# A change to a kernel

A Trainium2 kernel in Tile. Each change is traced through the code before it is run; then its result is given, and at the end why.

## The inputs

From the reference program:

~~~python
D_MODEL = 1024
BATCH = 1
SEQ = 1024
DEPTH = 1
RET_HEADS = 4
RET_DK = 128
RET_DV = 256
RET_CHUNK = 128
GLA_HEADS = 4
GLA_DK = 128
GLA_DV = 256
GLA_RANK = 16
GLA_TAU = 16.0
GLA_LOG_GATE_MIN = -1.0
GLA_CHUNK = 64
SWA_Q_HEADS = 16
SWA_KV_HEADS = 4
SWA_HEAD_DIM = 64
SWA_WINDOW = 128
N_BRANCH = 3
BRANCH_WIDTH = RET_HEADS * RET_DV
D_FF = -(-8 * D_MODEL // (3 * 256)) * 256
NORM_EPS = 1e-6
GN_EPS = 1e-5
IN_SPLITS = (
    RET_HEADS * RET_DK, RET_HEADS * RET_DK, RET_HEADS * RET_DV, RET_HEADS * RET_DV,
    GLA_HEADS * GLA_DK, GLA_HEADS * GLA_DK, GLA_HEADS * GLA_DV, GLA_HEADS * GLA_DV, GLA_RANK,
    SWA_Q_HEADS * SWA_HEAD_DIM, SWA_KV_HEADS * SWA_HEAD_DIM, SWA_KV_HEADS * SWA_HEAD_DIM,
    N_BRANCH * D_MODEL,
)
D_IN = sum(IN_SPLITS)
kernel_name = "hybrid_retnet_gla_swa_gated_block"
_drawn_inputs = setup_inputs
def setup_inputs(seed: int = 0) -> dict:
    key = jax.random.key(seed)
    ks = jax.random.split(key, 17)
    f32 = jnp.float32
    def nrm(k, shape, scale):
        return jax.random.normal(k, shape, f32) * scale
    def gain(k, n):
        return 1.0 + nrm(k, (DEPTH, n), 0.05)
    return {
        'x': nrm(ks[0], (BATCH, SEQ, D_MODEL), 1.0),
        'norm_mix_pre': gain(ks[1], D_MODEL),
        'norm_mix_post': gain(ks[2], D_MODEL),
        'w_in': nrm(ks[3], (DEPTH, D_MODEL, D_IN), D_MODEL ** -0.5),
        'ret_norm_w': gain(ks[4], RET_HEADS * RET_DV),
        'ret_norm_b': nrm(ks[5], (DEPTH, RET_HEADS * RET_DV), 0.02),
        'gla_w_alpha2': nrm(ks[6], (DEPTH, GLA_RANK, GLA_HEADS * GLA_DK), GLA_RANK ** -0.5),
        'gla_b_alpha': nrm(ks[7], (DEPTH, GLA_HEADS * GLA_DK), 0.1),
        'gla_norm_w': gain(ks[8], GLA_HEADS * GLA_DV),
        'attn_sinks': nrm(ks[9], (DEPTH, SWA_Q_HEADS), 0.5),
        'w_branch': nrm(ks[10], (DEPTH, N_BRANCH, BRANCH_WIDTH, D_MODEL), BRANCH_WIDTH ** -0.5),
        'w_out': nrm(ks[11], (DEPTH, D_MODEL, D_MODEL), D_MODEL ** -0.5),
        'norm_ffn_pre': gain(ks[12], D_MODEL),
        'norm_ffn_post': gain(ks[13], D_MODEL),
        'ffn_w_gate': nrm(ks[14], (DEPTH, D_MODEL, D_FF), D_MODEL ** -0.5),
        'ffn_w_up': nrm(ks[15], (DEPTH, D_MODEL, D_FF), D_MODEL ** -0.5),
        'ffn_w_down': nrm(ks[16], (DEPTH, D_FF, D_MODEL), D_FF ** -0.5),
    }
def setup_inputs(seed=0):
    import zlib
    import numpy as np
    out = dict(_drawn_inputs(seed))
    spreads = {}
    factors = {'ret_norm_b': 4.897, 'attn_sinks': 3.247}
    for name, (base, spread) in spreads.items():
        noise = np.random.default_rng([zlib.crc32(name.encode()), seed]).standard_normal(out[name].shape)
        drawn = base * np.exp(spread * noise) if base else spread * noise
        out[name] = __import__('jax').numpy.asarray(drawn.astype(out[name].dtype))
    for name, factor in factors.items():
        out[name] = (out[name] * factor).astype(out[name].dtype)
    return out
~~~

## The kernel

This version passes the check below. Parts that the changes do not touch are left out, as marked.

~~~python
from contextlib import ExitStack
import numpy as np
import concourse.bass as bass
import concourse.tile as tile
from concourse import mybir
from concourse._compat import with_exitstack
F32 = mybir.dt.float32
F32R = mybir.dt.float32r
AF = mybir.ActivationFunctionType
ALU = mybir.AluOpType
PSUM = bass.MemoryType.PSUM
DRAM = bass.MemoryType.DRAM
P = 128
S = 1024
D = 1024
NT = S // P
NK = D // P
H = 4
DK = 128
DV = 256
RANK = 16
W = 128
HQ = 16
HKV = 4
DH = 64
DFF = 2816
NF = DFF // P
MID = 64
EPS = 1e-6
GN_EPS = 1e-5
BIG = 1e30
TH = 512
NB = 18
ND = 45
RQ, RK, RV, RG = 0, 512, 1024, 2048
# ... lines 36 to 61 stand in the diff
    const = ctx.enter_context(tc.tile_pool(name="const", bufs=1))
    small = ctx.enter_context(tc.tile_pool(name="small", bufs=4))
    bp = ctx.enter_context(tc.tile_pool(name="bp", bufs=NB))
    dp = ctx.enter_context(tc.tile_pool(name="dp", bufs=ND))
    dram = ctx.enter_context(tc.tile_pool(name="dram", bufs=1, space=DRAM))
    psp = ctx.enter_context(tc.tile_pool(name="psp", bufs=8, space=PSUM))
    uid = [0]
    def nid():
        uid[0] += 1
        return uid[0]
    def bt(n, dt=F32):
        return bp.tile([P, TH], dt, name=f"{n}_{nid()}", tag="b")
    def br_(n):
        return bt(n, F32R)
    def dt_(n, dt=F32):
        return dp.tile([P, 1024], dt, name=f"{n}_{nid()}", tag="d")
    def bpair(n):
        t = dt_(n, F32R)
        return t[:, :TH], t[:, TH:]
    halves = lambda ap: [ap[:, ch * TH:(ch + 1) * TH] for ch in range(2)]
    def bank(n):
        return psp.tile([P, TH], F32, name=f"{n}_{nid()}", tag="ps")
    def raw_tile():
        return dt_("raw")
    def wt_pair():
        return dt_("wh", F32R), dt_("wl", F32R)
    def sm(n, cols):
        return small.tile([P, cols], F32, name=f"{n}_{nid()}", tag=n)
    def split(hi, lo, src, eng=None):
# ... lines 91 to 100 stand in the diff
        r = sm("rstd", 8)[:, :n]
        po.tensor_scalar(out=r, in0=ms, scalar1=eps, scalar2=None, op0=ALU.add)
        po.tensor_tensor(out=r, in0=r, in1=mhalf[:, :n], op=ALU.pow)
        return r
    def load_fm(wmat, c0):
        raw = raw_tile()
        sp.dma_start(out=raw.rearrange("p (k c) -> p k c", k=NK),
                     in_=wmat[:, c0:c0 + P].rearrange("(k p) c -> p k c", p=P))
        wh, wl = wt_pair()
        split(wh, wl, raw, lo_eng[0])
        return [(wh[:, k * P:(k + 1) * P], wl[:, k * P:(k + 1) * P]) for k in range(NK)]
    def load_tm(wmat, c0):
        res = []
        for half in range(2):
            raw = raw_tile()
            sp.dma_start(out=raw.rearrange("p (k c) -> p k c", k=4),
                         in_=wmat[half * 512:(half + 1) * 512, c0:c0 + 256].rearrange("(k p) c -> p k c", p=P))
            wh, wl = wt_pair()
# ... lines 119 to 121 left out
    def load_sv():
        res = []
        for k0, kn in ((0, 3), (3, 3), (6, 2)):
            raw = raw_tile()
# ... lines 126 to 129 left out
            wh, wl = wt_pair()
            split(wh[:, :kn * NSV], wl[:, :kn * NSV], raw[:, :kn * NSV], po)
            res += [(wh[:, k * NSV:(k + 1) * NSV], wl[:, k * NSV:(k + 1) * NSV]) for k in range(kn)]
        return res
    def load_row(wmat, r0):
        raw = raw_tile()
        sp.dma_start(out=raw, in_=wmat[r0:r0 + P, :])
        res = []
        for ch in range(2):
            a, b = bpair("row")
            split(a, b, raw[:, ch * TH:(ch + 1) * TH])
            res.append((a, b))
        return res
# ... lines 143 to 164 stand in the diff
        assert plan[i] == spec, (plan[i], spec)
        while len(ready) < len(plan) and sum(pairs[s[0]] for s in plan[i:len(ready) + 1]) <= 3:
            kind, m, c0 = plan[len(ready)]
            ready.append(load_sv() if kind == "sv" else (load_fm if kind == "fm" else load_tm)(mats[m], c0))
        at[0] += 1
        ws, ready[i] = ready[i], None
        return ws
    def proj_fm(ws, xs, ths=(0, 1)):
        ps = [bank("pf") for _ in ths]
        last = len(ws) - 1
        for k, ((wh, wl), x2) in enumerate(zip(ws, xs)):
            for p_, th in zip(ps, ths):
                pe.matmul(p_, lhsT=wh, rhs=x2[th][0], start=(k == 0), stop=False)
                pe.matmul(p_, lhsT=wh, rhs=x2[th][1], start=False, stop=False)
            for p_, th in zip(ps, ths):
                pe.matmul(p_, lhsT=wl, rhs=x2[th][0], start=False, stop=(k == last))
        return ps
    def proj_steps(spec, xs, done):
        ws = take(*spec)
        ps = [bank("pf"), bank("pf")]
        for k, ((wh, wl), x2) in enumerate(zip(ws, xs)):
# ... lines 186 to 194 left out
    def run(gen):
        for _ in gen:
            pass
    def mm3(ps, lhs, rhs, start, stop):
        (lh, ll), (rh, rl) = lhs, rhs
        pe.matmul(ps, lhsT=lh, rhs=rh, start=start, stop=False)
        pe.matmul(ps, lhsT=lh, rhs=rl, start=False, stop=False)
        pe.matmul(ps, lhsT=ll, rhs=rh, start=False, stop=stop)
    def proj_tm(ws, xs, th, j, ps):
        t = slice(j * P, (j + 1) * P)
        for k in range(NK):
            hi, lo = xs[k][th]
            mm3(ps, (hi[:, t], lo[:, t]), ws[k], k == 0, k == NK - 1)
    def rows_mm(lhs, rhs, apart=False):
        ps = [bank("pr"), bank("pr")]
# ... lines 210 to 222 left out
    sp.dma_start(out=ident, in_=cst_in[:, C_ID:C_ID + P])
    po.memset(mhalf, -0.5)
    xT = [[None, None] for _ in range(NK)]
# ... lines 226 to 263 left out
    def swa_values(*ts):
        pss = [bank("sv") for _ in ts]
        for k in range(NK):
            for t, ps in zip(ts, pss):
                hi, lo = (z[:, (t % 4) * P:(t % 4 + 1) * P] for z in xT[k][t // 4])
                mm3(ps[:, :NSV], (hi, lo), wsv[k], k == 0, k == NK - 1)
        for t, ps in zip(ts, pss):
            if t % 2 == 0:
                v2 = dt_("vhl", F32R)
                vhl.extend(v2[:, i * TH:(i + 1) * TH].rearrange("p (g c) -> p g c", g=HKV) for i in range(2))
            v = vhl[t]
            split(v[:, :, :DH], v[:, :, DH:], ps[:, :HKV * DH].rearrange("p (g c) -> p g c", g=HKV))
            ve.tensor_copy(out=ga[:, t, :], in_=ps[:, HKV * DH:NSV])
    xns = first_norm(0)
    first_transposes(0, xns)
    wsv = take("sv", "in", 0)
    xns = first_norm(1)
    swa_values(0, 1)
    swa_values(2)
# ... lines 283 to 295 stand in the diff
            for half in range(2):
                a = slice(half * DH, (half + 1) * DH)
                o = slice((1 - half) * DH, (2 - half) * DH)
                kh, kl = dt_("skh", F32R), dt_("skl", F32R)
                for th in range(2):
                    t = slice(th * TH, (th + 1) * TH)
                    split(kh[a, t], kl[a, t], ps[th][a, :])
                ve.tensor_copy(out=kh[o], in_=kh[a])
                ve.tensor_copy(out=kl[o], in_=kl[a])
                keys[kt * 2 + half] = (kh, kl)
        return proj_steps(("fm", "in", SK + kt * P), xT, done)
# ... lines 307 to 317 left out
        return proj_steps(("fm", "in", SQ + (2 * g + ct) * P), xT, done)
    def swa_scores(i):
# ... lines 320 to 327 left out
        bias = biases[g]
# ... lines 329 to 334 left out
        for pr in range(2):
# ... lines 336 to 352 left out
        ve.tensor_tensor(out=es, in0=nm, in1=snk[:, g * 4:g * 4 + 4], op=ALU.add)
        se.activation(out=es, in_=es, func=AF.Exp)
# ... lines 355 to 358 left out
        ve.tensor_tensor(out=es, in0=es, in1=rs, op=ALU.add)
        ve.reciprocal(out=rs, in_=es)
# ... lines 361 to 375 left out
    def swa_out(i, pts):
        g, n = divmod(i, NT)
        ps = bank("so")
# ... lines 379 to 384 left out
        p4 = ps.rearrange("p (i e t) -> p i e t", i=2, e=2)
        for e in range(2):
            dst = oo[0][e * DH:(e + 1) * DH, :, (n % 2) * P:(n % 2 + 1) * P]
# ... lines 388 to 397 left out
        sp.dma_start(out=al[:RANK, :], in_=alpha2)
        a3 = br_("a3")
        ve.tensor_copy(out=a3[:96, :], in_=zero[:96, :])
        se.copy(out=a3[:RANK, :], in_=al[:RANK, :])
        ve.tensor_tensor(out=a3[64:64 + RANK, :], in0=al[:RANK, :], in1=a3[:RANK, :], op=ALU.subtract)
        ve.tensor_copy(out=a3[32:32 + RANK, :], in_=a3[:RANK, :])
        gate_in["a"] = a3
        for th in range(2):
# ... lines 406 to 422 left out
        for th in range(2):
# ... lines 424 to 432 left out
        for th in range(2):
# ... lines 434 to 442 left out
        se.activation(out=end, in_=end, func=AF.Exp)
        se.activation(out=mid, in_=mid, func=AF.Exp)
# ... lines 445 to 447 left out
    def lin_qk(br, h, st):
        q0, k0 = (RQ, RK) if br == 0 else (GQ, GK)
        qf, kf = halves(dt_("qf")), halves(dt_("kf"))
        st["q"], st["k"] = qf, kf
        if br == 0:
            if h == 0:
                decay[0], decay[1] = halves(dt_("pp"))
                sp.dma_start(out=decay[0], in_=cst_in[:, C_PP:C_PP + H * P])
                sp.dma_start(out=decay[1], in_=cst_in[:, C_PM:C_PM + H * P])
            def scaled(dst, z):
                def done(ps):
                    mul = decay[z][:, h * P:(h + 1) * P].unsqueeze(1).broadcast_to([P, 4, P])
                    for th in range(2):
                        ve.tensor_tensor(out=chunked(dst[th]), in0=chunked(ps[th]), in1=mul, op=ALU.mult)
                return done
            done_q, done_k = scaled(qf, 0), scaled(kf, 1)
        else:
            for th in range(2):
                cent = gates_gla[h][0][th]
                se.activation(out=qf[th], in_=cent, func=AF.Exp)
                se.activation(out=kf[th], in_=cent, func=AF.Exp, scale=-1.0)
            def done_q(ps):
                for th in range(2):
                    ve.scalar_tensor_tensor(out=qf[th], in0=ps[th], scalar=DK ** -0.5, in1=qf[th],
                                            op0=ALU.mult, op1=ALU.mult)
            def done_k(ps):
                for th in range(2):
                    ve.tensor_tensor(out=kf[th], in0=ps[th], in1=kf[th], op=ALU.mult)
        yield from proj_steps(("fm", "in", q0 + h * DK), xT, done_q)
        yield from proj_steps(("fm", "in", k0 + h * DK), xT, done_k)
    def lin_scores(br, st):
        qs, ns, as_ = [], [], []
        for th in range(2):
# ... lines 481 to 493 left out
            a3, p3 = chunked(am), chunked(ps)
# ... lines 495 to 510 left out
    def lin_norm(br, y):
        mv = small.tile([P, 4, 2], F32, name=f"mv_{nid()}", tag="mv")
        yj = [y[:, j * DV:(j + 1) * DV] for j in range(4)]
        for j in range(4):
            st = sm("st", 6)
# ... lines 516 to 524 left out
        for j in range(4):
            if br == 0:
                ve.tensor_scalar(out=yj[j], in0=yj[j], scalar1=mv[:, j, 0:1], scalar2=r[:, j:j + 1],
                                 op0=ALU.subtract, op1=ALU.mult)
            else:
                ve.tensor_scalar(out=yj[j], in0=yj[j], scalar1=r[:, j:j + 1], scalar2=None, op0=ALU.mult)
    def lin_out(br, h, th, y, sgs):
        for i in range(2):
            ps = bank("yt")
            for j in range(4):
                pe.transpose(out=ps[:, j * P:(j + 1) * P], in_=y[:, j * DV + i * P:j * DV + (i + 1) * P],
# ... lines 536 to 541 stand in the diff
                ve.tensor_tensor(out=ot, in0=ot, in1=sgs[i, th], op=ALU.mult)
            else:
                ve.scalar_tensor_tensor(out=ot, in0=ps, scalar=vec[:, V_GW + c:V_GW + c + 1],
                                        in1=sgs[i, th], op0=ALU.mult, op1=ALU.mult)
            sp.dma_start(out=oT[br][c][:, th * TH:(th + 1) * TH], in_=ot)
# ... lines 547 to 553 stand in the diff
            vh, vl = dt_("vh", F32R), dt_("vl", F32R)
            for j in range(0, 4, 2):
                ps = bank("v")
                for j2 in range(2):
                    proj_tm(wv, xT, th, j + j2, ps[:, j2 * DV:(j2 + 1) * DV])
                    if j2 == 0:
                        yield
                e = slice(j * DV, (j + 2) * DV)
                split(vh[:, e], vl[:, e], ps)
                if th == 0 and j == 0:
                    st["s"] = lin_scores(br, st)
                st["v"] += [(vh[:, i * DV:(i + 1) * DV], vl[:, i * DV:(i + 1) * DV]) for i in (j, j + 1)]
                yield
    def lin_gates(br, h, st):
        g0 = RG if br == 0 else GG
        sgs = st["g"] = {}
        def silu_to(i):
            def done(ps):
                sgs[i, 0], sgs[i, 1] = halves(dt_("sg"))
                for th in range(2):
                    se.activation(out=sgs[i, th], in_=ps[th], func=AF.Silu)
            return done
        for i in range(2):
            yield from proj_steps(("fm", "in", g0 + h * DV + i * P), xT, silu_to(i))
    def lin_head(br, h, st, steps):
# ... lines 579 to 588 left out
        ys = [dt_("y"), dt_("y")]
        for c0 in range(0, NT, 2):
            pkv = bank("kv")
            po_ = bank("o")
            for c in (c0, c0 + 1):
# ... lines 594 to 599 left out
                if c < NT - 1:
# ... lines 601 to 610 left out
                    ve.scalar_tensor_tensor(out=uhl[1], in0=tmp, scalar=to_mid(c), in1=uhl[0], op0=ALU.mult,
                                            op1=ALU.subtract)
                    if c < NT - 2:
                        u = un
                        po.tensor_scalar(out=u, in0=tmp, scalar1=to_mid(c), scalar2=to_end(c + 1),
                                         op0=ALU.mult, op1=ALU.mult)
                if c == NT - 1:
                    se.copy(out=ys[1][:, 2 * DV:], in_=po_)
                next(steps)
            if c0 < NT - 2:
                se.copy(out=ys[c0 // 4][:, (c0 % 4) * DV:(c0 % 4 + 2) * DV], in_=po_)
# ... lines 622 to 628 stand in the diff
    run(swa_queries(0, 0))
    run(swa_queries(0, 1))
    state = {}
    def swa_fill():
        for g in range(1, HKV):
            if g == 2:
                yield from swa_keys(1)
            for ct in range(2):
                yield from swa_queries(g, ct)
        yield from lin_qk(0, 0, state)
# ... lines 639 to 648 left out
    for s in range(NT * HKV + 3):
        if s < NT * HKV:
            sc[s] = swa_scores(s)
        if 0 <= s - 1 < NT * HKV:
            swa_scale(s - 1, *sc[s - 1])
        if 0 <= s - 2 < NT * HKV:
            pts[s - 2] = swa_probs_t(s - 2, sc.pop(s - 2)[0])
        if s >= 3:
            swa_out(s - 3, pts.pop(s - 3))
        while filled < target[s]:
# ... lines 659 to 690 stand in the diff
        res = []
        for th in range(2):
            o = bpair("o")
            split(*o, raw[:, th * TH:(th + 1) * TH])
            res.append(o)
        return res
    mgd = [None] * NK
    ms_ = [[None, None] for _ in range(NK)]
    wo = []
# ... lines 700 to 706 stand in the diff
            dst = mgd[c][:, th * TH:(th + 1) * TH]
            if bi == 0:
# ... lines 709 to 732 stand in the diff
            if bi == nb - 1 and c == NK - 2:
# ... lines 734 to 743 stand in the diff
    wpost = dt_("wpost")
    sp.dma_start(out=wpost, in_=rows[0:1, :].partition_broadcast(P))
    def sum_sq(srcs, outs):
        ms = sm("ms2", 2)
        for ch in range(2):
            se.activation(out=outs[ch], in_=srcs[ch], func=AF.Square, scale=1.0 / 32.0, accum_out=ms[:, ch:ch + 1])
        r = sm("rr", 1)
        ve.scalar_tensor_tensor(out=r, in0=ms[:, 0:1], scalar=EPS, in1=ms[:, 1:2], op0=ALU.add, op1=ALU.add)
        po.tensor_tensor(out=r, in0=r, in1=mhalf[:, :1], op=ALU.pow)
        return r
# ... lines 754 to 766 left out
        sp.dma_start(out=xt, in_=x[t * P:(t + 1) * P, :])
# ... lines 768 to 773 left out
        sp.dma_start(out=x1d[t], in_=x1)
        xn = dt_("xn")
        ms = sm("ms", 1)
        se.activation(out=xn, in_=x1, func=AF.Square, scale=1.0 / 32.0, accum_out=ms)
        r = rstd_of(ms, 1, EPS)
        ve.tensor_scalar(out=xn, in0=x1, scalar1=r, scalar2=None, op0=ALU.mult)
        return xn
    def out_transpose(t, xn):
        th, ts_ = t // 4, slice((t % 4) * P, (t % 4 + 1) * P)
        if t % 4 == 0:
            for k in range(NK):
                h2f[k][th] = bt("h2f")
        for k0 in range(0, NK, 4):
            ps = bank("h2t")
            for k in range(k0, k0 + 4):
                pe.transpose(out=ps[:, (k - k0) * P:(k - k0 + 1) * P], in_=xn[:, k * P:(k + 1) * P], identity=ident)
# ... lines 790 to 896 stand in the diff
    for t in range(2):
        xns[t] = out_norm(t, pss[t], po)
    for c in range(NK):
        split_merged(c, 1)
    for t in range(2, NT):
        ps, = out_mm((t,))
        if t == 4:
            for t2 in range(3):
# ... lines 905 to 952 stand in the diff
    def down_load(tp, f):
        raw = raw_tile()
        sp.dma_start(out=raw, in_=w_down[f * P:(f + 1) * P, :])
        rf = bt("rf")
        sp.dma_start(out=rf, in_=fT[f][:, tp * TH:(tp + 1) * TH])
        wh, wl = wt_pair()
        split(wh, wl, raw)
        return moving("f", rf), list(zip(halves(wh), halves(wl)))
    def down_mm(ps, fs, ts_, first, last, chs=(0, 1)):
        for i, ((fh, fl), ws) in enumerate(fs):
# ... lines 963 to 969 left out
    blocks = [(tp, list(range(sum(sizes[:i]), sum(sizes[:i + 1])))) for tp in range(2) for i in range(len(sizes))]
    pss, nxt = {}, [down_load(*z) for z in [(blocks[0][0], f) for f in blocks[0][1]]]
    for bi, (tp, fs) in enumerate(blocks):
        cur = nxt
        if bi + 1 < len(blocks):
            nxt = [down_load(blocks[bi + 1][0], f) for f in blocks[bi + 1][1]]
        first, last = fs[0] == 0, fs[-1] == NF - 1
        for j in range(4):
            t = tp * 4 + j
            ts_ = slice(j * P, (j + 1) * P)
# ... lines 980 to 990 left out
            o = [bt("o"), bt("o")]
            r = sum_sq(pss[t], o)
            for ch in range(2):
                cs = slice(ch * TH, (ch + 1) * TH)
                ve.scalar_tensor_tensor(out=o[ch], in0=pss[t][ch], scalar=r, in1=wfp[ch], op0=ALU.mult, op1=ALU.mult)
                (po if t == NT - 1 and ch == 0 else ve).tensor_tensor(out=o[ch], in0=o[ch], in1=xt[:, cs], op=ALU.add)
                sp.dma_start(out=out[t * P:(t + 1) * P, cs], in_=o[ch])
            del pss[t]
def kernel(x, norm_mix_pre, norm_mix_post, w_in, ret_norm_w, ret_norm_b, gla_w_alpha2, gla_b_alpha, gla_norm_w,
           attn_sinks, w_branch, w_out, norm_ffn_pre, norm_ffn_post, ffn_w_gate, ffn_w_up, ffn_w_down):
# ... lines 1001 to 1012 stand in the diff
        "w_out": np.asarray(w_out)[0],
# ... lines 1014 to 1020 stand in the diff
    args = [nc.dram_tensor(k, v.shape, mybir.dt.from_np(v.dtype), kind="ExternalInput").ap()
            for k, v in arrays.items()]
    o = nc.dram_tensor("out_0", (S, D), F32, kind="ExternalOutput").ap()
    with tile.TileContext(nc) as tc:
        block_kernel(tc, *args, o)
    r = run_bass_kernel_spmd(nc, [arrays], core_ids=[0])
    return r.results[0]["out_0"].reshape(1, S, D)
~~~

## The check

Each version is built for the chip and then run in the instruction-level simulator with its race detector on. The run must end, and the outputs must be finite and agree with the reference within bounds. A version can fail by a data race, a semaphore race, a deadlock, NaN or inf, wrong values, a read of memory that it has not written, or a refusal by the build. The simulator fills memory that was never written with NaN and refuses most reads of bytes that still belong to an earlier tile. Tile gives a tile its slot at its first write; tiles of one tag take their slots in the order in which the code first writes them, while other ready work may be reordered; a deadlock over slots is found when the kernel is built.

## Change 1, to the kernel above

~~~diff
--- before.py
+++ after.py
@@ -36,26 +36,25 @@
 GQ, GK, GV, GG, GA = 3072, 3584, 4096, 5120, 6144
 SQ, SK, SV, GATE = 6160, 7184, 7440, 7696
 NSV = HKV * DH + RANK
-C_ID, C_CAUSAL, C_DIST, C_PP, C_PM, C_R = 0, 128, 256, 512, 1024, 1536
-NCONST = 1544
-V_PRE, V_RW, V_RB, V_GW, V_FFN, V_BA = 0, 8, 16, 24, 32, 40
-NVEC = 44
+C_ID, C_DIST, C_PP, C_PM = 0, 128, 384, 896
+NCONST = 1408
+V_PRE, V_RW, V_RB, V_GW, V_FFN, V_BA, V_SNK, V_R, V_CAUSAL = 0, 8, 16, 24, 32, 40, 44, 60, 68
+NVEC = 196
 def constants():
     c = np.zeros((P, NCONST), np.float32)
     i = np.arange(P, dtype=np.float64)
     c[:, C_ID:C_ID + P] = np.eye(P)
-    c[:, C_CAUSAL:C_CAUSAL + P] = i[:, None] <= i[None, :]
     dist = W + i[:, None] - np.arange(2 * W)[None, :]
     c[:, C_DIST:C_DIST + 2 * W] = np.where((dist >= 0) & (dist < W), dist, BIG)
     log_g = np.log1p(-np.exp2(-5.0 - np.arange(H, dtype=np.float32))).astype(np.float64)
     for h in range(H):
         c[:, C_PP + h * P:C_PP + (h + 1) * P] = (np.exp((i - MID) * log_g[h]) * DK ** -0.5)[None, :]
         c[:, C_PM + h * P:C_PM + (h + 1) * P] = np.exp((MID - i) * log_g[h])[None, :]
-        c[:, C_R + h] = np.exp(P * log_g[h])
-    c[:, C_R + H:C_R + 2 * H] = 1.0
-    return c
+    r = np.ones((P, 2 * H), np.float32)
+    r[:, :H] = np.exp(P * log_g)[None, :]
+    return c, r, (i[:, None] <= i[None, :]).astype(np.float32)
 @with_exitstack
-def block_kernel(ctx: ExitStack, tc: tile.TileContext, x, vecs, rows, sinks, alpha2, w_in, w_branch,
+def block_kernel(ctx: ExitStack, tc: tile.TileContext, x, vecs, rows, alpha2, w_in, w_branch,
                  w_out, w_gate, w_up, w_down, cst_in, out):
     nc = tc.nc
     pe, ve, se, po, sp = nc.tensor, nc.vector, nc.scalar, nc.gpsimd, nc.sync
@@ -91,10 +90,8 @@
         se.copy(out=hi, in_=src)
         (eng or ve).tensor_tensor(out=lo, in0=src, in1=hi, op=ALU.subtract)
     ident = const.tile([P, P], F32, name="ident")
-    causal = const.tile([P, P], F32, name="causal")
-    rret = const.tile([P, NCONST - C_R], F32, name="rret")
     vec = const.tile([P, NVEC], F32, name="vec")
-    snk = const.tile([P, HQ], F32, name="snk")
+    causal, rret, snk = vec[:, V_CAUSAL:V_CAUSAL + P], vec[:, V_R:V_R + 2 * H], vec[:, V_SNK:V_SNK + HQ]
     nsnk = const.tile([P, HQ], F32, name="nsnk")
     mhalf = const.tile([P, 8], F32, name="mhalf")
     def rstd_of(ms, n, eps):
@@ -143,22 +140,20 @@
     mats = {"in": w_in, **{("br", b): w_branch[b] for b in range(3)}}
     pairs = {"fm": 1, "tm": 2, "sv": 3}
     branch_order = (2, 0, 1)
+    G_EARLY = (0, 2 * H - 1)
     plan = [("sv", "in", 0)]
     plan += [("fm", "in", SK), ("fm", "in", SQ), ("fm", "in", SQ + P)]
     for g in range(1, HKV):
         if g == 2:
             plan += [("fm", "in", SK + P)]
         plan += [("fm", "in", SQ + (2 * g + ct) * P) for ct in range(2)]
-    for q0, k0, v0, g0 in ((RQ, RK, RV, RG), (GQ, GK, GV, GG)):
-        for h in range(H):
-            plan += [("fm", "in", q0 + h * DK), ("fm", "in", k0 + h * DK), ("tm", "in", v0 + h * DV),
-                     ("fm", "in", g0 + h * DV), ("fm", "in", g0 + h * DV + P)]
-    for br in branch_order:
-        gs = [("fm", "in", GATE + br * D + c * P) for c in range(NK)]
-        bs = [("fm", ("br", br), c * P) for c in range(NK)]
-        plan += gs[:2]
-        for c in range(NK):
-            plan += bs[c:c + 1] + gs[c + 2:c + 3]
+    for i in range(2 * H):
+        br, h = divmod(i, H)
+        q0, k0, v0, g0 = ((RQ, RK, RV, RG), (GQ, GK, GV, GG))[br]
+        plan += [("fm", "in", q0 + h * DK), ("fm", "in", k0 + h * DK), ("tm", "in", v0 + h * DV)]
+        if i in G_EARLY:
+            plan += [("fm", "in", g0 + h * DV), ("fm", "in", g0 + h * DV + P)]
+    plan += [("fm", ("br", br), c * P) for br in branch_order for c in range(NK)]
     ready, at, lo_eng = [], [0], [ve]
     def take(*spec):
         i = at[0]
@@ -283,13 +278,11 @@
     first_transposes(1, xns)
     for t in range(3, NT):
         swa_values(t)
-    sp.dma_start(out=snk, in_=sinks.partition_broadcast(P))
     dist = bt("dist")[:, :2 * W]
-    sp.dma_start(out=dist, in_=cst_in[:, C_DIST:C_DIST + 2 * W])
-    sp.dma_start(out=causal, in_=cst_in[:, C_CAUSAL:C_CAUSAL + P])
-    sp.dma_start(out=rret, in_=cst_in[:, C_R:])
+    po.dma_start(out=dist, in_=cst_in[:, C_DIST:C_DIST + 2 * W])
     po.tensor_scalar(out=nsnk, in0=snk, scalar1=-1.0, scalar2=None, op0=ALU.mult)
     oT = [[dram.tile([P, S], F32, name=f"oT_{b}_{c}") for c in range(NK)] for b in range(3)]
+    oN = [[dram.tile([P, S], F32, name=f"oN_{b}_{c}") for c in range(NK)] for b in range(2)]
     keys, queries, biases = {}, {}, {}
     def swa_keys(kt):
         def done(ps):
@@ -536,6 +529,14 @@
                              identity=ident)
             c = h * 2 + i
             ot = bt("ot")
+            if sgs is None:
+                if br == 0:
+                    se.activation(out=ot, in_=ps, func=AF.Identity,
+                                  scale=vec[:, V_RW + c:V_RW + c + 1], bias=vec[:, V_RB + c:V_RB + c + 1])
+                else:
+                    se.activation(out=ot, in_=ps, func=AF.Copy, scale=vec[:, V_GW + c:V_GW + c + 1])
+                sp.dma_start(out=oN[br][c][:, th * TH:(th + 1) * TH], in_=ot)
+                continue
             if br == 0:
                 se.activation(out=ot, in_=ps, func=AF.Identity,
                               scale=vec[:, V_RW + c:V_RW + c + 1], bias=vec[:, V_RB + c:V_RB + c + 1])
@@ -547,7 +548,7 @@
     def lin_values(br, h, st):
         wv = take("tm", "in", (RV if br == 0 else GV) + h * DV)
         st["v"] = []
-        hg = 4 * br + h - 1
+        hg = 4 * br + h - 2
         for th in range(2):
             if th == 1 and 0 <= hg < H:
                 gates_gla[hg] = gla_gate(hg)
@@ -622,7 +623,7 @@
             if c0 == 2:
                 lin_norm(br, ys[0])
         lin_norm(br, ys[1])
-        return [lambda th=th: lin_out(br, h, th, ys[th], st["g"]) for th in range(2)]
+        return [lambda th=th: lin_out(br, h, th, ys[th], st.get("g")) for th in range(2)]
     gates_gla = {}
     lo_eng[0] = po
     run(swa_keys(0))
@@ -659,32 +660,223 @@
             next(fill)
             filled += 1
     lo_eng[0] = ve
+    KH = NK // 2
+    tsum = {n: [dram.tile([P, 1024], F32, name=f"{n}_{k}") for k in range(KH)] for n in ("t1", "t2", "t3", "t4")}
+    def h_sums(k):
+        (b11, b12), (b21, b22), (t3, t2) = (halves(dt_(n)) for n in ("ha", "hb", "hs"))
+        for o, (hi, lo) in ((b22, xT[k + KH][1]), (b12, xT[k][1]), (b11, xT[k][0]), (b21, xT[k + KH][0])):
+            po.tensor_tensor(out=o, in0=hi, in1=lo, op=ALU.add)
+        po.tensor_tensor(out=t3, in0=b22, in1=b12, op=ALU.subtract)
+        po.tensor_tensor(out=t2, in0=t3, in1=b11, op=ALU.add)
+        po.tensor_tensor(out=b22, in0=b22, in1=t2, op=ALU.subtract)
+        po.tensor_tensor(out=b21, in0=b21, in1=t2, op=ALU.subtract)
+        for n, src in (("t2", t2), ("t3", t3), ("t1", b22), ("t4", b21)):
+            pr = dt_(n, F32R)
+            split(pr[:, :TH], pr[:, TH:], src)
+            sp.dma_start(out=tsum[n][k], in_=pr.bitcast(F32))
     pending = []
     heads = [(0, h) for h in range(H)] + [(1, h) for h in range(H)]
     for i, (br, h) in enumerate(heads):
         if i == 0:
             gla_gate_inputs()
-            nxt = {}
-            pending += lin_head(br, h, state, lin_qk(0, 1, nxt))
-            state = nxt
-            continue
-        if i == 1:
-            for f in pending:
-                f()
-            pending = []
         else:
-            state = {}
-            for n, _ in enumerate(lin_qk(br, h, state)):
-                if n % 4 == 3 and pending:
+            for n, _ in enumerate(lin_values(br, h, state)):
+                if n % 3 == 2 and pending:
                     pending.pop(0)()
-        run(lin_values(br, h, state))
-        pending += lin_head(br, h, state, lin_gates(br, h, state))
-    def branch_gate(br, c):
-        ps = proj_fm(take("fm", "in", GATE + br * D + c * P), xT)
-        gts = halves(dt_("gt"))
-        for th in range(2):
-            se.activation(out=gts[th], in_=ps[th], func=AF.Sigmoid)
-        return gts
+        if 1 <= i <= KH:
+            h_sums(i - 1)
+        nxt = {}
+        steps = lin_qk(*heads[i + 1], nxt) if i + 1 < len(heads) else lin_gates(br, h, state)
+        pending += lin_head(br, h, state, steps)
+        state = nxt
+    def moving(name, src):
+        pr = bpair(name)
+        split(*pr, src)
+        return pr
+    def snap(ps):
+        c = bt("sn")
+        se.copy(out=c, in_=ps)
+        return c
+    class Pairs:
+        def __init__(self, mv, keys, load, out, lead):
+            self.mv, self.keys, self.load, self.out, self.lead = mv, keys, load, out, lead
+            self.raw, self.ops, self.x, self.z, self.sn = {}, {}, {}, {}, {}
+        def fetch(self, upto):
+            for n in self.keys[:upto]:
+                if n not in self.raw:
+                    self.raw[n] = self.load(n)
+        def blocks(self, n):
+            hi, lo = wt_pair()
+            split(hi, lo, self.raw[n][0])
+            self.ops[n] = {"a11": (hi[:, :TH], lo[:, :TH]), "a12": (hi[:, TH:], lo[:, TH:])}
+        def sums(self, n):
+            (a11, a12), (a21, a22) = halves(self.raw[n][0]), halves(self.raw[n][1])
+            ve.tensor_tensor(out=a11, in0=a11, in1=a21, op=ALU.subtract)
+            self.ops[n]["s3"] = moving("s3", a11)
+            ve.tensor_tensor(out=a11, in0=a22, in1=a11, op=ALU.subtract)
+            self.ops[n]["s2"] = moving("s2", a11)
+            ve.tensor_tensor(out=a21, in0=a21, in1=a22, op=ALU.add)
+            ve.tensor_tensor(out=a12, in0=a12, in1=a11, op=ALU.subtract)
+        def split(self, n, name):
+            src = {"s1": self.raw[n][1][:, :TH], "a22": self.raw[n][1][:, TH:], "s4": self.raw[n][0][:, TH:]}
+            self.ops[n][name] = moving(name, src[name])
+        def product(self, n, ps, a, b, start):
+            wh, wl = self.ops[n].pop(a)
+            if callable(self.mv[b]):
+                self.mv[b] = self.mv[b]()
+            for k, (hi, lo) in enumerate(self.mv[b]):
+                h, l = wh[:, k * P:(k + 1) * P], wl[:, k * P:(k + 1) * P]
+                pe.matmul(ps, lhsT=h, rhs=hi, start=(start and k == 0), stop=False, skip_group_check=True)
+                pe.matmul(ps, lhsT=h, rhs=lo, start=False, stop=False, skip_group_check=True)
+                pe.matmul(ps, lhsT=l, rhs=hi, start=False, stop=(k == KH - 1), skip_group_check=True)
+        def p1(self, n):
+            self.x[n] = bank("x")
+            self.product(n, self.x[n], "a11", "b11", True)
+            self.sn[n] = [snap(self.x[n])]
+        def p2(self, n):
+            y = bank("y")
+            self.product(n, y, "a12", "b21", True)
+            self.out(n, 0, 0, y, self.sn[n].pop())
+        def p6(self, n):
+            self.product(n, self.x[n], "s2", "t2", False)
+            self.sn[n].append(snap(self.x[n]))
+        def p5(self, n):
+            self.z[n] = bank("z")
+            self.product(n, self.z[n], "s1", "t1", True)
+        def p7(self, n):
+            self.product(n, self.x[n], "s3", "t3", False)
+            self.out(n, 1, 1, self.z[n], snap(self.x[n]))
+        def p4(self, n):
+            self.product(n, self.x[n], "a22", "t4", False)
+            self.out(n, 1, 0, self.x.pop(n), None)
+        def p3(self, n):
+            self.product(n, self.z[n], "s4", "b22", False)
+            self.out(n, 0, 1, self.z.pop(n), self.sn.pop(n).pop())
+            del self.raw[n], self.ops[n]
+        def steps(self):
+            keys, lead = self.keys, self.lead
+            first = keys[:lead]
+            self.fetch(lead)
+            for i, n in enumerate(first):
+                self.blocks(n)
+                self.p1(n)
+                yield
+                self.p2(n)
+                if i == 0:
+                    self.sums(n)
+                yield
+            for i, n in enumerate(first):
+                if i:
+                    self.sums(n)
+                self.p6(n)
+                yield
+            self.fetch(lead + 1)
+            for n in first:
+                self.split(n, "s1")
+                self.p5(n)
+                yield
+            for n in first:
+                self.p7(n)
+                yield
+            if lead < len(keys):
+                self.blocks(keys[lead])
+                self.p1(keys[lead])
+                yield
+            for n in first:
+                self.split(n, "a22")
+                self.p4(n)
+                yield
+            self.fetch(lead + 2)
+            if lead < len(keys):
+                self.p2(keys[lead])
+                yield
+            for i, n in enumerate(first):
+                self.split(n, "s4")
+                if i == len(first) - 1 and lead < len(keys):
+                    self.sums(keys[lead])
+                    self.split(keys[lead], "s1")
+                self.p3(n)
+                yield
+            if lead < len(keys):
+                self.split(keys[lead], "a22")
+                self.split(keys[lead], "s4")
+            for i in range(lead, len(keys)):
+                n, nxt = keys[i], keys[i + 1] if i + 1 < len(keys) else None
+                self.fetch(i + 3)
+                self.p6(n)
+                yield
+                if nxt is not None:
+                    self.blocks(nxt)
+                self.p5(n)
+                yield
+                if nxt is not None:
+                    self.sums(nxt)
+                self.p7(n)
+                yield
+                if nxt is not None:
+                    self.p1(nxt)
+                    self.split(nxt, "s1")
+                    yield
+                self.p4(n)
+                yield
+                if nxt is not None:
+                    self.p2(nxt)
+                    self.split(nxt, "a22")
+                    yield
+                self.p3(n)
+                if nxt is not None:
+                    self.split(nxt, "s4")
+                yield
+    def load_pair(w0, c0, w1, c1):
+        r = raw_tile(), raw_tile()
+        for raw, wmat, c in zip(r, (w0, w1), (c0, c1)):
+            sp.dma_start(out=raw.rearrange("p (k c) -> p k c", k=NK),
+                         in_=wmat[:, c:c + P].rearrange("(k p) c -> p k c", p=P))
+        return r
+    gT = [[dram.tile([P, S], F32, name=f"gT_{b}_{c}") for c in range(NK)] for b in range(3)]
+    gkeys = [(br, 2 * h, None) for i, (br, h) in enumerate(heads) if i not in G_EARLY]
+    gkeys += [(br, c, "gate") for br in branch_order for c in range(0, NK, 2)]
+    gcol = lambda n: (GATE + n[0] * D if n[2] else (RG, GG)[n[0]]) + n[1] * P
+    norms = {}
+    def gate_load(n):
+        if not n[2]:
+            norms[n] = [dt_("on"), dt_("on")]
+            for row in range(2):
+                sp.dma_start(out=norms[n][row], in_=oN[n[0]][n[1] + row])
+        return load_pair(w_in, gcol(n), w_in, gcol(n) + P)
+    def gate_out(n, row, th, ps, add):
+        g = bt("go")
+        src = ps
+        if add is not None:
+            ve.tensor_tensor(out=g, in0=ps, in1=add, op=ALU.add)
+            src = g
+        br, c, gate = n
+        se.activation(out=g, in_=src, func=AF.Sigmoid if gate else AF.Silu)
+        t = slice(th * TH, (th + 1) * TH)
+        if not gate:
+            ve.tensor_tensor(out=g, in0=g, in1=norms[n][row][:, t], op=ALU.mult)
+        sp.dma_start(out=(gT if gate else oT)[br][c + row][:, t], in_=g)
+    def moving_from(name):
+        def make():
+            res = []
+            for k in range(KH):
+                pr = dt_(name, F32R)
+                sp.dma_start(out=pr.bitcast(F32), in_=tsum[name][k])
+                res.append((pr[:, :TH], pr[:, TH:]))
+            return res
+        return make
+    mv = {"b11": [xT[k][0] for k in range(KH)], "b21": [xT[k + KH][0] for k in range(KH)],
+          "b22": [xT[k + KH][1] for k in range(KH)]}
+    mv.update({n: moving_from(n) for n in ("t1", "t2", "t3", "t4")})
+    del xT
+    gates = Pairs(mv, gkeys, gate_load, gate_out, 2)
+    for i, _ in enumerate(gates.steps()):
+        if pending:
+            pending.pop(0)()
+        if i == 0:
+            for n in ("t2", "t1", "t3", "t4"):
+                mv[n] = mv[n]()
+    del gates, mv
     def load_o(br, c):
         raw = raw_tile()
         sp.dma_start(out=raw, in_=oT[br][c])
@@ -700,7 +892,10 @@
     def split_merged(c, th):
         ms_[c][th] = bpair("mg")
         split(*ms_[c][th], mgd[c][:, th * TH:(th + 1) * TH])
-    def branch_evac(bi, c, ps, gts):
+    def branch_evac(bi, br, c, ps):
+        gt = dt_("gt")
+        sp.dma_start(out=gt, in_=gT[br][c])
+        gts = halves(gt)
         if bi == 0:
             mgd[c] = dt_("mgd")
         for th in range(2):
@@ -709,24 +904,18 @@
                 ve.tensor_tensor(out=dst, in0=ps[th], in1=gts[th], op=ALU.mult)
             else:
                 ve.tensor_tensor(out=gts[th], in0=ps[th], in1=gts[th], op=ALU.mult)
-                (ve if bi == 2 else po).tensor_tensor(out=dst, in0=dst, in1=gts[th], op=ALU.add)
+                ve.tensor_tensor(out=dst, in0=dst, in1=gts[th], op=ALU.add)
     nb = len(branch_order)
-    gates = [branch_gate(branch_order[0], 0)]
-    os_ = [load_o(branch_order[0], c) for c in range(4)]
-    for f in pending:
-        f()
-    os_ += [load_o(branch_order[0], c) for c in range(4, NK)]
-    gates.append(branch_gate(branch_order[0], 1))
+    os_ = [load_o(branch_order[0], c) for c in range(NK)]
     for bi, br in enumerate(branch_order):
+        nxt = []
         for c in range(NK):
             ps = proj_fm(take("fm", ("br", br), c * P), os_)
-            if c == NK - 1 and bi < nb - 1:
-                nxt = [load_o(branch_order[bi + 1], c2) for c2 in range(4)]
+            if bi < nb - 1 and c >= NK - 4:
+                nxt.append(load_o(branch_order[bi + 1], len(nxt)))
             if c == NK - 1 and bi == nb - 1:
                 wo += [load_row(w_out, k * P) for k in range(2, 4)]
-            branch_evac(bi, c, ps, gates.pop(0))
-            if c + 2 < NK:
-                gates.append(branch_gate(br, c + 2))
+            branch_evac(bi, br, c, ps)
             if bi == nb - 1 and c == NK - 3:
                 for c2 in range(NK - 2):
                     split_merged(c2, 0)
@@ -734,10 +923,7 @@
                 split_merged(c, 0)
                 wo += [load_row(w_out, k * P) for k in range(2)]
         if bi < nb - 1:
-            nbr = branch_order[bi + 1]
-            gates.append(branch_gate(nbr, 0))
-            os_ = nxt + [load_o(nbr, c2) for c2 in range(4, NK)]
-            gates.append(branch_gate(nbr, 1))
+            os_ = nxt + [load_o(branch_order[bi + 1], c2) for c2 in range(len(nxt), NK)]
     split_merged(NK - 1, 0)
     wo += [load_row(w_out, k * P) for k in range(4, NK)]
     x1d = [dram.tile([P, D], F32, name=f"x1_{t}") for t in range(NT)]
@@ -790,107 +976,51 @@
             for k in range(k0, k0 + 4):
                 src = ps[:, (k - k0) * P:(k - k0 + 1) * P]
                 g = vec[:, V_FFN + k:V_FFN + k + 1]
-                if k0 == 0:
-                    se.activation(out=h2f[k][th][:, ts_], in_=src, func=AF.Copy, scale=g)
-                else:
-                    ve.tensor_scalar(out=h2f[k][th][:, ts_], in0=src, scalar1=g, scalar2=None, op0=ALU.mult)
-    def moving(name, src):
-        pr = bpair(name)
-        split(*pr, src)
-        return pr
-    KH = NK // 2
-    mv = {n: [None] * KH for n in ("b11", "b21", "b22", "t1", "t2", "t3", "t4")}
-    def moving_half0():
+                se.activation(out=h2f[k][th][:, ts_], in_=src, func=AF.Copy, scale=g)
+    tsums = []
+    def h2_block(kk, th):
+        return lambda: [moving("b", h2f[k][th]) for k in kk]
+    def h2_t2():
+        res = []
         for k in range(KH):
-            mv["b11"][k] = moving("b11", h2f[k][0])
-        for k in range(KH):
-            mv["b21"][k] = moving("b21", h2f[k + KH][0])
-    def moving_half1():
-        sums = {}
-        for k in range(KH):
-            b11, b12, b21, b22 = h2f[k][0], h2f[k][1], h2f[k + KH][0], h2f[k + KH][1]
             t3, t2 = halves(dt_("t32"))
-            ve.tensor_tensor(out=t3, in0=b22, in1=b12, op=ALU.subtract)
-            ve.tensor_tensor(out=t2, in0=t3, in1=b11, op=ALU.add)
-            mv["t2"][k] = moving("t2", t2)
-            sums[k] = t3, t2
-        for k in range(KH):
-            b21, b22 = h2f[k + KH][0], h2f[k + KH][1]
-            t3, t2 = sums[k]
+            ve.tensor_tensor(out=t3, in0=h2f[k + KH][1], in1=h2f[k][1], op=ALU.subtract)
+            ve.tensor_tensor(out=t2, in0=t3, in1=h2f[k][0], op=ALU.add)
+            res.append(moving("t2", t2))
+            tsums.append((t3, t2))
+        return res
+    def h2_t1():
+        res = []
+        for k, (t3, t2) in enumerate(tsums):
+            b21, b22 = h2f[k + KH]
             ve.tensor_tensor(out=b21, in0=b21, in1=t2, op=ALU.subtract)
             ve.tensor_tensor(out=t2, in0=b22, in1=t2, op=ALU.subtract)
-            mv["t1"][k] = moving("t1", t2)
-        for k in range(KH):
-            mv["t3"][k] = moving("t3", sums[k][0])
-        for k in range(KH):
-            mv["t4"][k] = moving("t4", h2f[k + KH][0])
-        for k in range(KH):
-            mv["b22"][k] = moving("b22", h2f[k + KH][1])
+            res.append(moving("t1", t2))
+        return res
+    lower, upper = range(KH), range(KH, NK)
+    mv = {"b11": h2_block(lower, 0), "b21": h2_block(upper, 0), "b22": h2_block(upper, 1), "t2": h2_t2, "t1": h2_t1,
+          "t3": lambda: [moving("t3", t3) for t3, _ in tsums], "t4": h2_block(upper, 0)}
     fT = [dram.tile([P, S], F32, name=f"fT_{f}") for f in range(NF)]
-    rw, st8, bk, fo = {}, {}, {}, {}
-    def up_load(f):
-        rw[f] = raw_tile(), raw_tile()
-        for r, wmat in zip(rw[f], (w_gate, w_up)):
-            sp.dma_start(out=r.rearrange("p (k c) -> p k c", k=NK),
-                         in_=wmat[:, f * P:(f + 1) * P].rearrange("(k p) c -> p k c", p=P))
-    def up_blocks(f):
-        hi, lo = wt_pair()
-        split(hi, lo, rw[f][0])
-        st8[f] = {"a11": (hi[:, :TH], lo[:, :TH]), "a12": (hi[:, TH:], lo[:, TH:])}
-    def up_sums(f):
-        (a11, a12), (a21, a22) = halves(rw[f][0]), halves(rw[f][1])
-        s1, s2, s3, s4 = bt("s1"), bt("s2"), bt("s3"), bt("s4")
-        ve.tensor_tensor(out=s3, in0=a11, in1=a21, op=ALU.subtract)
-        ve.tensor_tensor(out=s2, in0=a22, in1=s3, op=ALU.subtract)
-        ve.tensor_tensor(out=s1, in0=a21, in1=a22, op=ALU.add)
-        ve.tensor_tensor(out=s4, in0=a12, in1=s2, op=ALU.subtract)
-        rw[f] = {"s1": s1, "s2": s2, "s3": s3, "s4": s4, "a22": a22}
-    def up_split(f, *names):
-        for n in names:
-            st8[f][n] = moving(n, rw[f][n])
-    def product(f, name, ps, a, b, start):
-        (wh, wl), bs = st8[f].pop(a), mv[b]
-        for k in range(KH):
-            h, l = wh[:, k * P:(k + 1) * P], wl[:, k * P:(k + 1) * P]
-            pe.matmul(ps, lhsT=h, rhs=bs[k][0], start=(start and k == 0), stop=False, skip_group_check=True)
-            pe.matmul(ps, lhsT=h, rhs=bs[k][1], start=False, stop=False, skip_group_check=True)
-            pe.matmul(ps, lhsT=l, rhs=bs[k][0], start=False, stop=(k == KH - 1), skip_group_check=True)
-    def snap(f, ps):
-        c = bt("sn")
-        se.copy(out=c, in_=ps)
-        return c
-    def up_p1(f):
-        bk[f] = {"x": bank("x")}
-        product(f, "p1", bk[f]["x"], "a11", "b11", True)
-        bk[f]["s1"] = snap(f, bk[f]["x"])
-    def up_p2(f):
-        y = bank("y")
-        product(f, "p2", y, "a12", "b21", True)
-        fo[f] = halves(dt_("fo"))
-        ve.tensor_tensor(out=fo[f][0], in0=y, in1=bk[f].pop("s1"), op=ALU.add)
-        se.activation(out=fo[f][0], in_=fo[f][0], func=AF.Silu)
-    def up_p6(f):
-        product(f, "p6", bk[f]["x"], "s2", "t2", False)
-        bk[f]["s2"] = snap(f, bk[f]["x"])
-    def up_p5(f):
-        bk[f]["z"] = bank("z")
-        product(f, "p5", bk[f]["z"], "s1", "t1", True)
-    def up_p7(f):
-        product(f, "p7", bk[f]["x"], "s3", "t3", False)
-        c = snap(f, bk[f]["x"])
-        ve.tensor_tensor(out=c, in0=bk[f]["z"], in1=c, op=ALU.add)
-        bk[f]["c22"] = c
-    def up_p4(f):
-        product(f, "p4", bk[f]["x"], "a22", "t4", False)
-        ve.tensor_tensor(out=fo[f][0], in0=bk[f]["x"], in1=fo[f][0], op=ALU.mult)
-        sp.dma_start(out=fT[f][:, :TH], in_=fo[f][0])
-    def up_p3(f):
-        product(f, "p3", bk[f]["z"], "s4", "b22", False)
-        ve.tensor_tensor(out=fo[f][1], in0=bk[f]["z"], in1=bk[f]["s2"], op=ALU.add)
-        se.activation(out=fo[f][1], in_=fo[f][1], func=AF.Silu)
-        ve.tensor_tensor(out=fo[f][1], in0=bk[f]["c22"], in1=fo[f][1], op=ALU.mult)
-        sp.dma_start(out=fT[f][:, TH:], in_=fo[f][1])
-        del bk[f], fo[f], rw[f], st8[f]
+    fo = {}
+    def up_out(f, row, th, ps, add):
+        if f not in fo:
+            fo[f] = halves(dt_("fo"))
+        o = fo[f][th]
+        if row == 0:
+            ve.tensor_tensor(out=o, in0=ps, in1=add, op=ALU.add)
+            se.activation(out=o, in_=o, func=AF.Silu)
+            if th == 0:
+                return
+            ps = fo.pop(f, None) and fc.pop(f)
+        elif th == 1:
+            fc[f] = add
+            ve.tensor_tensor(out=add, in0=ps, in1=add, op=ALU.add)
+            return
+        ve.tensor_tensor(out=o, in0=ps, in1=o, op=ALU.mult)
+        sp.dma_start(out=fT[f][:, th * TH:(th + 1) * TH], in_=o)
+    fc = {}
+    up = Pairs(mv, list(range(NF)), lambda f: load_pair(w_gate, f * P, w_up, f * P), up_out, 3)
+    ups = up.steps()
     h2f = [[None, None] for _ in range(NK)]
     xns = {}
     pss = out_mm((0, 1))
@@ -905,48 +1035,23 @@
                 out_transpose(t2, xns.pop(t2))
         if t == 5:
             out_transpose(3, xns.pop(3))
-            moving_half0()
+            up.fetch(1)
+            mv["b11"] = mv["b11"]()
+            mv["b21"] = mv["b21"]()
         if t == 6:
-            up_load(0)
+            up.fetch(2)
             out_transpose(4, xns.pop(4))
         if t == 7:
-            up_load(1)
-            up_blocks(0)
+            up.fetch(3)
             out_transpose(5, xns.pop(5))
         xns[t] = out_norm(t, ps, po if t < NT - 1 else ve)
-    up_p1(0)
+    next(ups)
     out_transpose(6, xns.pop(6))
-    up_p2(0)
-    up_blocks(1)
+    next(ups)
+    next(ups)
     out_transpose(7, xns.pop(7))
-    up_p1(1)
-    moving_half1()
-    up_sums(0)
-    up_split(0, "s2", "s1", "s3", "a22", "s4")
-    up_p2(1)
-    for f in range(NF):
-        nxt = f + 1 < NF
-        if f + 2 < NF:
-            up_load(f + 2)
-        if nxt and f:
-            up_blocks(f + 1)
-        up_p6(f)
-        if nxt:
-            up_sums(f + 1)
-        up_p5(f)
-        if nxt:
-            up_split(f + 1, "s2", "s1")
-        up_p7(f)
-        if nxt and f:
-            up_p1(f + 1)
-        if nxt:
-            up_split(f + 1, "s3", "a22")
-        up_p4(f)
-        if nxt and f:
-            up_p2(f + 1)
-        if nxt:
-            up_split(f + 1, "s4")
-        up_p3(f)
+    run(ups)
+    del up, ups, mv
     wfp = halves(dt_("wfp"))
     for ch in range(2):
         sp.dma_start(out=wfp[ch], in_=rows[1:2, ch * TH:(ch + 1) * TH].partition_broadcast(P))
@@ -1001,12 +1106,13 @@
     import concourse.bacc as bacc
     from concourse.bass_utils import run_bass_kernel_spmd
     col = lambda a: np.asarray(a).reshape(-1, P).T
+    cst, r_end, causal = constants()
     arrays = {
         "x": np.asarray(x)[0],
         "vecs": np.concatenate([col(norm_mix_pre), col(ret_norm_w), col(ret_norm_b), col(gla_norm_w),
-                                col(norm_ffn_pre), col(gla_b_alpha)], axis=1),
+                                col(norm_ffn_pre), col(gla_b_alpha),
+                                np.broadcast_to(np.asarray(attn_sinks), (P, HQ)), r_end, causal], axis=1),
         "rows": np.concatenate([np.asarray(norm_mix_post), np.asarray(norm_ffn_post)], axis=0),
-        "sinks": np.asarray(attn_sinks)[0],
         "alpha2": np.asarray(gla_w_alpha2)[0],
         "w_in": np.asarray(w_in)[0],
         "w_branch": np.asarray(w_branch)[0],
@@ -1014,7 +1120,7 @@
         "w_gate": np.asarray(ffn_w_gate)[0],
         "w_up": np.asarray(ffn_w_up)[0],
         "w_down": np.asarray(ffn_w_down)[0],
-        "cst_in": constants(),
+        "cst_in": cst,
     }
     arrays = {f"in_{k}": np.ascontiguousarray(v) for k, v in arrays.items()}
     nc = bacc.Bacc("TRN2", target_bir_lowering=False, num_devices=1, dynamic_dma_scratch_size=4096)
~~~

### Trace

1. The diff, hunk by hunk.
 - Constants: `causal`, `rret` and `snk` become slices of `vec` (NVEC 196). `cst_in` shrinks to 1408 columns.
 - `plan`: gate projections stay only for heads 0 and 7 (`G_EARLY`). After them come 24 branch entries.
 - `dist` is loaded by a `po` DMA. DRAM tiles `oN` are new.
 - `lin_out` gains a path to `oN`, and `hg` becomes `4 * br + h - 2`.
 - New: `h_sums` (tag "d", DRAM `tsum`), class `Pairs` (tags "d", "b", "ps") and a gates phase with lead 2 that writes `gT` and `oT`.
 - Branches: `branch_evac` reads `gT`. FFN up: `Pairs` with lead 3.
 - Host: `vecs` is widened and `sinks` dropped.

2. Constants. The `vecs` widths are 8+8+8+8+8+4+16+8+128 = 196, and the offsets 44, 60 and 68 match. `C_PP` = 384 and `C_PM` = 896 end at 1408. `r[:, :H]` takes the four-element `log_g`.
 Bytes per partition: the old const tiles are 512+512+32+176+64+64+32 = 1392, the new ones 512+784+64+32 = 1392. The pools are unchanged, so space closes.

3. Plan against takes. Head 0 steps `lin_qk(0, 1)`, then `lin_values(0, 1)` takes the "tm" entry, and so on. At i = 7 the steps are `lin_gates(1, 3)`. The plan lists q, k, v per head with two g entries for i = 0 and i = 7, so the assert holds.
 Is `gates_gla[0]` made before `lin_qk(1, 0)`? It is made in `lin_values` of i = 2 and first read in `lin_head` of i = 3. Closed.

4. Pending outputs. `lin_values` yields 8 times, so `n % 3 == 2` fires at n = 2 and 5 while `pending` holds two entries. Heads 1 to 6 have no "g", so `st.get("g")` is None and they write `oN[0][2..7]` and `oN[1][0..5]`. Those are exactly the entries named by the `None` keys in `gkeys`. Closed.

5. Algebra of `Pairs`. s3 = a11−a21, s2 = a22−s3, s1 = a21+a22, s4 = a12−s2. t3 = b22−b12, t2 = t3+b11, t1 = b22−t2, t4 = b21−t2.
 Bank x runs P1, +P6, +P7, +P4; z runs P5, +P3. The outputs are C11 = P1+P2, C22 = U3+P5, C21 = U3+a22·t4 and C12 = U2+P5+P3, which is Winograd's form.
 Each x and z owns its bank, so no other start clears its written-bits; the Trainium skill's PSUM page says a `first_mm` clears the whole bank in the quadrants it writes. For lead 3 the peak is four x and three z, 7 of 8 banks. Closed.

6. Does Tile hold a tile until its Python name dies? The passing code never deletes `h2f` (16 "b" tiles of 18), yet its down phase writes `rf` and two `o` tiles. Release therefore follows the last access, and `norms` staying in a dict is harmless by itself.

7. Slots of tag "d" (ND = 45) that stay live through the gates phase.
 - `xT` holds 32 arrays of 512 columns, which do not fit in the 18 "b" slots, so they are "d" tiles, two arrays each. b11, b21 and b22 are 12 hi/lo pairs, hence at least 12 tiles.
 - `moving_from` writes one "d" tile per k for each of t1 to t4: 16. Every key reads them, so they last the whole phase.
 - `take` at the last g entry: the `while` allows `sum(...) <= 3`, so plan[i] (1) plus two branch "fm" entries (2) are admitted. Both branch weights are split into `wh` and `wl` before the gates phase and read only in the branch loop: 4 tiles.
 Fixed total: 12+16+4 = 32, leaving 13.

8. First trips of `steps()`, lead 2. `fetch(2)` takes 4 raws and 4 `on` tiles: 40 once the t tiles are in.
 While those load at i == 0, block 0 (2), `ys[1]` (1) and the two `sg` tiles are also live: 45, exactly full. p2 frees two, `sums(0)` takes two, and the second pending `lin_out` frees three: 42. Block 1 comes and goes, then p6 on both keys leaves only s3 of each key: 32+4+4+2 = 42.

9. `self.fetch(lead + 1)` loads key 2, which is also a `None` key: two `on` tiles and two raws, 46 wanted. Does it stop here? The s3 tiles are freed by the P7 matmuls, which need only x, s3 and t3. Nothing of tag "d" stands between, and ready work may be reordered, so P7 can run early. That leaves 44: 32 fixed, 6 raws, 6 `on`. The s1 of each key can use the 45th slot and be freed by p5 in turn. This point closes on reordering.

10. Next in code: `self.blocks(keys[lead])`, with `hi, lo = wt_pair()` and `split`. The most favourable count before it is:
 - 32 fixed.
 - Raws of keys 0, 1, 2: 6. For keys 0 and 1, `raw[0][:, TH:]` still waits for `split(n, "s4")` and `raw[1][:, TH:]` for `split(n, "a22")`, both later.
 - `on` of keys 0, 1, 2: 6. Row 0 is read again after p3, and row 1 after p4.
 The total is 44. `hi` takes slot 45 and `lo` needs slot 46.

11. Can any of the 45 be freed without `lo`?
 - Raws 0 and 1 need the a22 and s4 pairs, which are "d" tiles first written after `lo`, so they cannot overtake it.
 - The `on` tiles of keys 0 and 1 wait for P3 and P4, which need those pairs. Key 2's wait for its own products.
 - `hi` is held by P1 and P2 of key 2, and `split` also reads it to make `lo`.
 - The x and t tiles are read by keys 2 to 17.
 - The branch weights wait for `load_o`, which writes "d" tiles later still.
 Nothing can be freed, so the slot wait is circular.

12. Could an extra free slot hide? `b12` and `ys` are already counted as gone, s3 and s1 are taken as freed at the earliest moment, and tiles of elided code are counted as zero. Unseen lines could only add holders.

13. Remaining places. In the up phase there are no `on` tiles and no prefetched branch weights: 28 plus raws and pairs fits more easily. `h_sums` holds three work tiles plus its outgoing pairs, before `ys` exists. The DRAM tiles `tsum`, `gT` and `oN` are written in full before they are read. The DMAs on `bitcast(F32)` views are F32 to F32, so they ask for no cast.

14. Forecast: the arithmetic and indices agree, but the gates phase wants 46 slots of tag "d" with 45 present, at the first `blocks(keys[lead])`. It happens on every schedule, because tag order fixes the first writes. The build should report a deadlock over slots.

Verdict before the run: it deadlocks (chance of passing: 8 in 100).

### Result

The version deadlocked.

~~~text
DeadlockException: Deadlock detected!
Tile wl_1343_8508 (needed by I-8510, InstTensorTensor from kernel.py::91) is waiting for a slot of tag 'd' of pool 'dp' (bufs=45); all of that tag's slots are held by hT_25_149, hT_26_153, hT_27_157, hT_28_161, hT_29_165, hT_30_169, hT_31_173, hT_32_177, hT_72_360, hT_74_368, hT_76_376, hT_78_384, on_1280_8227, on_1281_8228, on_1284_8235, on_1285_8236, on_1330_8429, on_1331_8430, raw_1282_8231, raw_1283_8232, raw_1286_8239, raw_1287_8240, raw_1332_8433, raw_1333_8434, t1_1300_8286, t1_1301_8288, t1_1302_8290, t1_1303_8292, t2_1296_8278, t2_1297_8280, t2_1298_8282, t2_1299_8284, t3_1304_8294, t [cut]
If the tiles on a line above must be live at the same time, raise bufs= for their tag or give some of them another tag.
  line 1130, in kernel: with tile.TileContext(nc) as tc:
~~~

## Trying a fix

Steps 7 to 11 found this. The waiting `wl_1343` is step 10's `lo`, first written by `split` in `blocks(keys[lead])`; the cut holder list shows 12 `hT`, 6 `on` and 6 `raw` tiles. The `on` tiles, loaded in `gate_load` though only `gate_out` reads them, must leave tag "d".

~~~diff
--- before.py
+++ after.py
@@ -838,10 +838,5 @@
     gkeys += [(br, c, "gate") for br in branch_order for c in range(0, NK, 2)]
     gcol = lambda n: (GATE + n[0] * D if n[2] else (RG, GG)[n[0]]) + n[1] * P
-    norms = {}
     def gate_load(n):
-        if not n[2]:
-            norms[n] = [dt_("on"), dt_("on")]
-            for row in range(2):
-                sp.dma_start(out=norms[n][row], in_=oN[n[0]][n[1] + row])
         return load_pair(w_in, gcol(n), w_in, gcol(n) + P)
     def gate_out(n, row, th, ps, add):
@@ -855,5 +850,7 @@
         t = slice(th * TH, (th + 1) * TH)
         if not gate:
-            ve.tensor_tensor(out=g, in0=g, in1=norms[n][row][:, t], op=ALU.mult)
+            on = bt("on")
+            sp.dma_start(out=on, in_=oN[br][c + row][:, t])
+            ve.tensor_tensor(out=g, in0=g, in1=on, op=ALU.mult)
         sp.dma_start(out=(gT if gate else oT)[br][c + row][:, t], in_=g)
     def moving_from(name):
~~~

Without `on`, the failing point needs 32 fixed, 6 raws and 2 block tiles: 40. The later loop peaks near 43 of 45: 32 fixed, 4 raws and 7 pairs. Tag "b" gains one short-lived half row beside a few `sn` and `go` tiles, well under 18. The branch and up phases also count below 45. The remaining risk is a fault that the build never reached, such as left-out holders or a refusal of the `bitcast` loads. Chance of passing: 77 in 100.

The patched version passed the check.

The run confirms that freeing the 6 `on` slots lets the build finish and that the outputs agree; the patched version was not run on a chip. The patch cures the fault for the check. It gives up the early fetch of whole `on` rows: each half row is now requested inside `gate_out`. The run shows that moving the `on` tiles out of tag "d" is enough; it does not show that they "must" leave that tag, as was written before it. The forecast's 40 and 43 are counts resting partly on left-out lines, and the run prints neither.

## Why change 1 failed

The rule that decides the case is the check's own: Tile gives a tile its slot at its first write, and tiles of one tag are first written in code order. A holder whose last reader needs a tile written later in that order can therefore never make room for an earlier one.

Before the change, the heads' gate projections ran in `lin_gates` and `lin_out` multiplied by `sgs` at once. No normalised row had to wait in tag "d" beside the weights of three keys.

On a chip. The build stops while the instructions are being ordered, so no program exists and nothing reaches a chip.

The trace in hindsight. Steps 10 and 11 decided it, and both hold.

Step 7 inferred the `xT` tiles partly from left-out lines; the message bears out its count. Step 9 relied on ready work being reordered so that P7 frees the s3 pairs early. No `s3` or `s1` stands between `raw` and `t1` in the sorted list, which settles that doubt. The two branch weights fall in the cut part, so their four tiles are likely rather than shown.

Step 13's remark on the up phase was not tested by the failing build. The patched version passed with that phase unchanged, so it does fit.

To carry over. When a change prefetches side operands under a shared tag, count that tag's live tiles at each new first write, including weights prefetched for the next phase, and ask whether any holder's last reader needs a tile written later in the code. Here, loading the side operand at its point of use, under another tag, broke the wait.
